# A change to a kernel

A Trainium2 kernel in raw Bass. Each change is traced through the code before it is run; then its result is given, and at the end why.

## The inputs

From the reference program:

~~~python
D_MODEL = 1024
BATCH = 1
SEQ = 1024
DEPTH = 1
D_POOL = D_MODEL
POOL_WINDOWS = (2, 4, 8, 16)
N_POOL_GROUPS = len(POOL_WINDOWS)
POOL_GROUP = D_POOL // N_POOL_GROUPS
D_REC = D_MODEL
HEAD_DIM = 128
N_REC_HEADS = D_REC // HEAD_DIM
CHUNK = 64
D_MIX = D_POOL + D_REC
D_IN_PROJ = 2 * D_POOL + 4 * D_REC
EPS = 1e-6
kernel_name = "hybrid_pool_hgrn2_parallel_heads"
_drawn_inputs = setup_inputs
def setup_inputs(seed: int = 0) -> dict:
    key = jax.random.key(seed)
    ks = jax.random.split(key, 9)
    f32 = jnp.float32
    return {
        "x": jax.random.normal(ks[0], (BATCH, SEQ, D_MODEL), f32),
        "norm1_g": 1.0 + 0.02 * jax.random.normal(ks[1], (DEPTH, D_MODEL), f32),
        "w_in": jax.random.normal(ks[2], (DEPTH, D_MODEL, D_IN_PROJ), f32) * D_MODEL ** -0.5,
        "pool_w": jax.random.normal(ks[3], (DEPTH, N_POOL_GROUPS, POOL_GROUP, POOL_GROUP), f32) * POOL_GROUP ** -0.5,
        "pool_scale": 1.0 + 0.02 * jax.random.normal(ks[4], (DEPTH, D_POOL), f32),
        "lb_logits": 0.5 * jax.random.normal(ks[5], (DEPTH + 1, D_REC), f32),
        "rec_norm_g": 1.0 + 0.02 * jax.random.normal(ks[6], (DEPTH, D_REC), f32),
        "w_out": jax.random.normal(ks[7], (DEPTH, D_MIX, D_MODEL), f32) * D_MIX ** -0.5,
        "final_norm_g": 1.0 + 0.02 * jax.random.normal(ks[8], (D_MODEL,), f32),
    }
def setup_inputs(seed=0):
    import zlib
    import numpy as np
    out = dict(_drawn_inputs(seed))
    spreads = {}
    factors = {'norm1_g': 3.745,
     'pool_scale': 23.983,
     'rec_norm_g': 60.264,
     'final_norm_g': 8.95,
     'lb_logits': 3.698}
    for name, (base, spread) in spreads.items():
        noise = np.random.default_rng([zlib.crc32(name.encode()), seed]).standard_normal(out[name].shape)
        drawn = base * np.exp(spread * noise) if base else spread * noise
        out[name] = __import__('jax').numpy.asarray(drawn.astype(out[name].dtype))
    for name, factor in factors.items():
        out[name] = (out[name] * factor).astype(out[name].dtype)
    return out
~~~

## The kernel

This version passes the check below. Parts that the changes do not touch are left out, as marked.

~~~python
import concourse.bass as bass
from concourse import mybir
from contextlib import ExitStack
def hybrid_pool_hgrn2_kernel(nc, x, norm1_g, w_in, pool_w, pool_scale, lb_logits,
                             rec_norm_g, w_out, final_norm_g, out):
    f32 = mybir.dt.float32
    f32r = mybir.dt.float32r
    u32 = mybir.dt.uint32
    ALU = mybir.AluOpType
    ACT = mybir.ActivationFunctionType
    AX = mybir.AxisListType
    ds = bass.ds
    P = 128
    T, D = x.shape[1], x.shape[2]
    KT = D // P
    TT = T // P
    HALF = 512
    NH = T // HALF
    C = P
    HC = C // 2
    HEADS = D // P
    GROUPS = pool_w.shape[1]
    PT = D // GROUPS // P
    EPS = 1e-6
    PAD = 16
    BLOCKS = HEADS + GROUPS
    UNITS = 4 * BLOCKS
    SLOTS = HEADS + PT * GROUPS
    OG = 2
    OT = TT // OG
    POOL_IN, POOL_GATE, QC, FC, VC, GC = (k * D for k in range(6))
# ... lines 32 to 35 left out
    out_v = out[0].rearrange("(t p) d -> t p d", p=P)
    ctx = ExitStack()
    with ctx:
        def sb(name, shape, dt=f32):
            return ctx.enter_context(nc.sbuf_tensor(name, shape, dt))
        def sem(name):
            return ctx.enter_context(nc.semaphore(name))
        h_hi = sb("h_hi", [P, KT, T], f32r)
        h_lo = sb("h_lo", [P, KT, T], f32r)
        Y = sb("Y", [P, SLOTS, T])
        w_raw = sb("w_raw", [P, 2, KT * P])
        w_hi = sb("w_hi", [P, 2, KT * P], f32r)
        w_lo = sb("w_lo", [P, 2, KT * P], f32r)
        m_hi = sb("m_hi", [P, T + 2 * PT * P], f32r)
        m_lo = sb("m_lo", [P, T + 2 * PT * P], f32r)
        Qp = sb("Qp", [P, PAD + T])
        Kp = sb("Kp", [P, PAD + T])
        Fp = sb("Fp", [P, PAD + T])
        Gp = sb("Gp", [P, PAD + T])
        Q, K, F, G = (b[:, PAD:PAD + T] for b in (Qp, Kp, Fp, Gp))
        V = sb("V", [P, T])
        X1 = sb("X1", [P, T])
        AT = sb("AT", [P, TT, C])
        S = sb("S", [P, T])
# ... lines 60 to 66 stand in the diff
        eps = sb("eps", [P, 1])
        lbl = sb("lbl", [P, 2, HEADS])
        lbm = sb("lbm", [P, HEADS])
        lb = sb("lb", [P, HEADS])
        omlb = sb("omlb", [P, HEADS])
        rg = sb("rg", [P, HEADS])
        psc = sb("psc", [P, HEADS])
        ss = sb("ss", [P, TT])
        rms = sb("rms", [P, TT])
        rin = sb("rin", [P, TT])
# ... lines 77 to 83 stand in the diff
        grow_loaded = sem("grow_loaded")
        w_loaded = [sem(f"w_loaded{i}") for i in range(2)]
# ... lines 86 to 91 stand in the diff
        consts = sem("consts")
        const_step = sem("const_step")
        ss_ready = sem("ss_ready")
        rms_ready = sem("rms_ready")
        rin_ready = sem("rin_ready")
        xn_ready = sem("xn_ready")
        xT_ready = sem("xT_ready")
        hhi_ready = sem("hhi_ready")
        hlo_ready = sem("hlo_ready")
        lb_step = sem("lb_step")
        lb_exp = sem("lb_exp")
        whi_ready = sem("whi_ready")
        wlo_ready = sem("wlo_ready")
        unit_done = sem("unit_done")
        fsig_ready = sem("fsig_ready")
        qsig_ready = sem("qsig_ready")
        gsig_ready = sem("gsig_ready")
        vT_ready = sem("vT_ready")
# ... lines 110 to 115 stand in the diff
        fk_ready = sem("fk_ready")
        q_ready = sem("q_ready")
        tree = sem("tree")
        state = sem("state")
# ... lines 120 to 125 left out
        kdtr_done = sem("kdtr_done")
        kv_done = sem("kv_done")
        o_done = sem("o_done")
        mean_done = sem("mean_done")
        u_ready = sem("u_ready")
        pool_step = sem("pool_step")
        pool_dd = sem("pool_dd")
        dhi_ready = sem("dhi_ready")
# ... lines 134 to 136 left out
        psig_ready = sem("psig_ready")
        pgate_ready = sem("pgate_ready")
        mix_done = sem("mix_done")
        py_ready = sem("py_ready")
        yhi_ready = sem("yhi_ready")
        ylo_ready = sem("ylo_ready")
        tile_done = sem("tile_done")
        res_ready = sem("res_ready")
# ... lines 145 to 147 left out
        fin_ready = sem("fin_ready")
# ... lines 149 to 163 left out
        RES = [AT[:].rearrange("p c t -> p (c t)"), GATE[:], S[:], SIG[:]]
        @block.gpsimd
        def _(pool):
# ... lines 167 to 173 left out
            pool.affine_select(out=masks[:, 0, :], in_=masks[:, 0, :], compare_op=ALU.is_equal, fill=0.0,
                               base=0, pattern=[[-2, HC]], channel_multiplier=1).then_inc(const_step, 1)
            spans = [(1, 2, 2)] + [(1 + k, 2 * m, m) for k, m in enumerate(LEVELS[:4], 1)]
            for k, pair, width in spans:
                m = pair // 2
                mk = masks[:, k, :].rearrange("p (n m) -> p n m", m=m)
                pool.affine_select(out=mk, in_=mk, compare_op=ALU.is_ge, fill=0.0, base=0,
                                   pattern=[[-pair, HC // m], [0, m]], channel_multiplier=1).then_inc(const_step, 1)
            pool.wait_ge(const_step, 3 + len(spans))
            for k, pair, width in spans:
                m = pair // 2
# ... lines 185 to 201 stand in the diff
                if not first:
                    sp.wait_ge(wlo_ready, n - 1)
                sp.dma_start(w_raw[:, slot, :].rearrange("p (k n) -> p k n", n=P), src).then_inc(w_loaded[slot], 16)
# ... lines 205 to 211 stand in the diff
                    sp.wait_ge(mean_done, HEADS)
                else:
                    sp.wait_ge(pwlo_ready, g)
                sp.dma_start(X1[:, 0:2 * PT * P].rearrange("p (a c n) -> p a c n", a=1, c=PT),
                             pool_w_v[ds(g, 1)].rearrange("a p c n -> p a c n")).then_inc(pw_loaded, 16)
            def load_out_pair(n, row):
                for u in range(2):
                    sp.wait_ge(wlo_ready, n + u - 1)
                    sp.dma_start(w_raw[:, u, :].rearrange("p (a n) -> p a n", a=1),
                                 w_out_v[:, ds(row + u, 1), :]).then_inc(w_loaded[u], 16)
            for t in range(TT):
                sp.dma_start(Y[:, SLOTS - TT + t, :], x_v[t]).then_inc(x_loaded[t], 16)
# ... lines 224 to 235 left out
            for o in range(OG):
                n0 = UNITS + SLOTS * o
                with sp.Fori(0, HEADS // 2) as j:
                    load_out_pair(n0 + 2 * j, (SLOTS - HEADS) + 2 * j)
                if o == 0:
                    sp.wait_ge(py_ready, PT * GROUPS)
                    sp.dma_start(V[:], final_norm_g.partition_broadcast(P)).then_inc(gfin_loaded, 16)
                for t, b in enumerate((Q, K, F, G)):
                    if o:
                        sp.wait_ge(res_ready, OT * (o - 1) + t + 1)
# ... lines 246 to 251 stand in the diff
                act.wait_ge(w_loaded[slot], half_n * 16 + 16)
                if not (isinstance(half_n, int) and half_n == 0):
                    act.wait_ge(unit_done, half_n * 2 + slot - 1)
                act.activation(w_hi[:, slot, :], w_raw[:, slot, :], ACT.Copy).then_inc(whi_ready, 1)
            act.dma_start(S[:], norm1_g.partition_broadcast(P)).then_inc(grow_loaded, 16)
            with nc.allow_non_contiguous_dma("parameters of 4 KB, transposed by the load"):
                act.dma_start(lbl[:], lb_logits.rearrange("l (h p) -> p l h", p=P)).then_inc(params_loaded, 16)
                act.dma_start(rg[:], rec_norm_g[0].rearrange("(h p) -> p h", p=P)).then_inc(params_loaded, 16)
                act.dma_start(psc[:], pool_scale[0].rearrange("(h p) -> p h", p=P)).then_inc(params_loaded, 16)
            def token_rms(t):
# ... lines 262 to 264 left out
                act.activation(X1[:], Y[:, SLOTS - TT + t, :], ACT.Square,
                               accum_out=ss[:, t:t + 1]).then_inc(ss_ready, 1)
                act.wait_ge(ss_ready, t + 1)
                act.activation(rms[:, t:t + 1], ss[:, t:t + 1], ACT.Sqrt, bias=eps[:, 0:1],
                               scale=1.0 / D).then_inc(rms_ready, 1)
            def high_h(t):
                act.wait_ge(xT_ready, t + 1)
# ... lines 272 to 277 stand in the diff
                if t + 2 < TT:
                    token_rms(t + 2)
                high_h(t)
                if t == 2:
                    split_hi(0, 0)
                if t == 4:
                    split_hi(0, 1)
            act.wait_ge(lb_step, 3)
            act.activation(lbl[:], lbl[:], ACT.Exp).then_inc(lb_exp, 1)
            def copy_level(h, j, m):
                act.wait_ge(lvl_done, LVLS * h + j + 1)
                act.wait_ge(at_dve, AD * h + AD)
                for n in range(HC // m):
                    rows = slice(2 * m * n, 2 * m * n + m)
                    act.activation(AT[rows, :, 2 * m * n + m:2 * m * n + 2 * m],
                                   lv(j).rearrange("p (c t) -> p c t", t=HC)[rows, :, m * n:m * n + m],
                                   ACT.Copy).then_inc(at_act, 1)
            def finish_a(h):
                copy_level(h, 7, 64)
                act.wait_ge(unit_done, 4 * h + 4)
                act.wait_ge(q_ready, h + 1)
                act.activation(SIG[:], PJ[1][:], ACT.Sigmoid).then_inc(gsig_ready, 1)
            def finish_b(h):
                act.wait_ge(kdtr_done, h + 1)
# ... lines 302 to 307 stand in the diff
            def head(i, first=False, last=False):
                if not first:
                    finish_a(i - 1)
                    split_hi(2 * i, 1)
                    finish_b(i - 1)
                act.wait_ge(unit_done, 4 * i + 1)
                if not first:
                    act.wait_ge(tree, TS * (i - 1) + 4)
                act.activation(F, PJ[0][:], ACT.Sigmoid).then_inc(fsig_ready, 1)
                split_hi(2 * i + 1, 0)
                if not first:
                    finish_c(i - 1)
                act.wait_ge(unit_done, 4 * i + 2)
                if not first:
                    act.wait_ge(gate_ready, i)
                act.activation(SIG[:], PJ[1][:], ACT.Sigmoid).then_inc(qsig_ready, 1)
# ... lines 324 to 330 stand in the diff
                act.activation(V[:], R[:], ACT.Copy).then_inc(v_ready, 1)
                copy_level(i, 6, 32)
            act.wait_ge(consts, N_CONSTS)
# ... lines 334 to 353 stand in the diff
                    finish_c(HEADS - 1)
                act.wait_ge(pw_loaded, 16 * g + 16)
                if not first:
                    act.wait_ge(mix_done, 2 * g)
                act.activation(m_hi[:, T:], X1[:, 0:2 * PT * P], ACT.Copy).then_inc(pwhi_ready, 1)
# ... lines 359 to 382 stand in the diff
                act.activation(m_hi[:, slot * HALF:(slot + 1) * HALF].rearrange("p (a n) -> p a n", a=1),
                               Y[:, ds(j, 1), o * HALF:(o + 1) * HALF], ACT.Copy).then_inc(yhi_ready, 1)
            def out_pair(o, j):
                y_hi(o, 2 * j, 0)
                split_hi((UNITS + SLOTS * o) // 2 + j, 1)
                y_hi(o, 2 * j + 1, 1)
                split_hi((UNITS + SLOTS * o) // 2 + j + 1, 0)
            def tile_rms(n):
                act.wait_ge(res_ready, n + 1)
                if n:
                    act.wait_ge(fss_ready, n)
                act.activation(X1[:], RES[n % OT], ACT.Square, accum_out=ss[:, n:n + 1]).then_inc(fss_ready, 1)
                act.wait_ge(fss_ready, n + 1)
                act.activation(rms[:, n:n + 1], ss[:, n:n + 1], ACT.Sqrt, bias=eps[:, 0:1],
                               scale=1.0 / D).then_inc(frms_ready, 1)
# ... lines 398 to 410 stand in the diff
                    tile_rms(OT * (o - 1) + 3)
                with act.Fori(1, SLOTS // 2 - 1) as j:
                    out_pair(o, j)
                if o < OG - 1:
                    out_pair(o, SLOTS // 2 - 1)
            y_hi(OG - 1, SLOTS - 2, 0)
            split_hi((UNITS + SLOTS * OG) // 2 - 1, 1)
            y_hi(OG - 1, SLOTS - 1, 1)
            for t in range(OT):
                tile_rms(OT * (OG - 1) + t)
        @block.vector
        def _(dve):
            def split_lo(n, slot):
                dve.wait_ge(whi_ready, n + 1)
                dve.tensor_tensor(w_lo[:, slot, :], w_raw[:, slot, :], w_hi[:, slot, :].bitcast(f32),
# ... lines 426 to 432 stand in the diff
                                         op0=ALU.mult, op1=ALU.mult).then_inc(xn_ready, 1)
            def low_h(t):
                dve.wait_ge(hhi_ready, t + 1)
# ... lines 436 to 446 stand in the diff
                if t + 1 < TT:
                    normalise(t + 1)
                low_h(t)
                if t == 2:
# ... lines 451 to 456 stand in the diff
            dve.reciprocal(omlb[:], lbm[:]).then_inc(lb_step, 1)
            dve.wait_ge(lb_step, 5)
            dve.tensor_tensor(lb[:], lbl[:, 0, :], omlb[:], ALU.mult).then_inc(lb_step, 1)
            dve.wait_ge(lb_step, 6)
            dve.tensor_scalar(omlb[:], lb[:], -1.0, 1.0, ALU.mult, ALU.add).then_inc(lb_step, 1)
            dve.wait_ge(lb_step, 7)
            def column(b, i):
                return b[:, ds(i, 1)]
            def tree_stage(h, k, m):
                for b, half in ((K, 0), (Q, 1)):
                    other = seg_total(m).rearrange("p (n two) -> p n two", two=2)[:, :, 1 - half:2 - half]
                    dve.tensor_tensor(pair_half(b, m, half), pair_half(b, m, half),
                                      other.to_broadcast([P, T // (2 * m), m]), ALU.mult).then_inc(tree, 1)
# ... lines 470 to 481 left out
            def finish_b(h):
# ... lines 483 to 485 left out
                dve.tensor_tensor(GATE[:], PJ[1][:], SIG[:], ALU.mult).then_inc(gate_ready, 1)
                dve.wait_ge(kv_done, h + 1)
                dve.tensor_copy(S[:, C:2 * C], R[:, 0:C]).then_inc(state, 1)
                for c in range(1, TT - 1):
                    dve.wait_ge(state, (TT - 1) * h + c)
                    o = GOFF[C] + c
                    dve.scalar_tensor_tensor(out=S[:, (c + 1) * C:(c + 2) * C], in0=S[:, c * C:(c + 1) * C],
                                             scalar=G[:, o:o + 1], in1=R[:, c * C:(c + 1) * C],
                                             op0=ALU.mult, op1=ALU.add).then_inc(state, 1)
                dve.wait_ge(sq_ready, h + 1)
# ... lines 496 to 501 stand in the diff
                dve.wait_ge(orin_ready, h + 1)
                dve.tensor_tensor(Y[:, ds(h, 1), :].rearrange("p a t -> p (a t)"), GATE[:], S[:],
                                  ALU.mult).then_inc(y_ready, 1)
            def head(i, first=False):
                if not first:
# ... lines 507 to 510 left out
                dve.tensor_scalar(F, F, column(omlb, i), column(lb, i), ALU.mult, ALU.add).then_inc(fk_ready, 1)
                dve.wait_ge(fk_ready, 2 * i + 1)
                dve.tensor_scalar(K, F, -1.0, 1.0, ALU.mult, ALU.add).then_inc(fk_ready, 1)
# ... lines 514 to 547 left out
            steps = [0]
# ... lines 549 to 551 left out
            def pooled(g, c, u):
                w = 2 << g
                dve.wait_ge(u_ready, 2 * g + c + 1)
                if g or c:
                    dve.wait_ge(dlo_ready, 2 * g + c)
                bufs = [Gp, Qp]
                src = u
                for k in range(g + 1):
                    dst = bufs[k % 2]
                    sh = 1 << k
                    done(dve.tensor_tensor(dst[:, PAD:], src[:, PAD:], src[:, PAD - sh:PAD + T - sh], ALU.add))
                    dve.wait_ge(pool_step, steps[0])
                    src = dst
                n = w - 1
                done(dve.tensor_tensor(fix[:, 0:n], src[:, PAD:PAD + n], rcount[:, 0:n], ALU.mult))
                dve.wait_ge(pool_step, steps[0])
                done(dve.scalar_tensor_tensor(out=Q, in0=src[:, PAD:], scalar=1.0 / w, in1=u[:, PAD:],
                                              op0=ALU.mult, op1=ALU.subtract))
                dve.wait_ge(pool_step, steps[0])
                dve.tensor_tensor(Q[:, 0:n], fix[:, 0:n], u[:, PAD:PAD + n], ALU.subtract).then_inc(pool_dd, 1)
# ... lines 572 to 596 stand in the diff
                pooled(g, 0, Kp)
                dve.wait_ge(pwhi_ready, g + 1)
# ... lines 599 to 616 stand in the diff
                dve.tensor_tensor(m_lo[:, cols].rearrange("p (a n) -> p a n", a=1),
                                  Y[:, ds(j, 1), o * HALF:(o + 1) * HALF],
                                  m_hi[:, cols].bitcast(f32).rearrange("p (a n) -> p a n", a=1),
                                  ALU.subtract).then_inc(ylo_ready, 1)
            def out_pair(o, j):
                n = UNITS + SLOTS * o + 2 * j
                y_lo(o, 2 * j, 0)
                split_lo(n + 1, 1)
                y_lo(o, 2 * j + 1, 1)
# ... lines 626 to 638 stand in the diff
                dve.wait_ge(frms_ready, n + 1)
                dve.reciprocal(rin[:, n:n + 1], rms[:, n:n + 1]).then_inc(frin_ready, 1)
                dve.wait_ge(frin_ready, n + 1)
                dve.wait_ge(gfin_loaded, 16)
# ... lines 643 to 663 stand in the diff
            y_lo(OG - 1, SLOTS - 2, 0)
            split_lo(UNITS + SLOTS * OG - 1, 1)
            y_lo(OG - 1, SLOTS - 1, 1)
            n0 = OT * (OG - 1)
            for t in range(OT):
                residual(n0 + t)
# ... lines 670 to 673 left out
        def _(pe):
            def steps(slot, lo, hi, halves=range(NH)):
                for k in range(lo, hi):
                    cols = slice(k * P, (k + 1) * P)
                    for a, b, first, last in ((w_hi, h_hi, True, False), (w_hi, h_lo, False, False),
                                              (w_lo, h_hi, False, True)):
                        for h in halves:
                            mm = pe.matmul(PJ[slot][:, h * HALF:(h + 1) * HALF], a[:, slot, cols],
                                           b[:, k, h * HALF:(h + 1) * HALF],
                                           start=(k == 0 and first), stop=(k == KT - 1 and last),
                                           skip_group_check=True)
                if hi == KT and halves[-1] == NH - 1:
                    mm.then_inc(unit_done, 1)
            def chunk(b, c):
                return b[:, c * C:(c + 1) * C]
            def level(h, j):
# ... lines 690 to 703 left out
                for c in range(TT):
                    mm = pe.matmul(lv(j)[:, c * HC:(c + 1) * HC], chunk(K, c), pair_half(chunk(Q, c), m, which),
                                   start=True, stop=True)
                mm.then_inc(lvl_done, 1)
            def v_transposes(h):
# ... lines 709 to 711 left out
                for c in range(TT):
                    mm = pe.transpose(chunk(R, c), chunk(X1, c), ident[:])
                mm.then_inc(vtr_done, 1)
            def k_transposes(h):
                pe.wait_ge(tree, TS * h + TS)
                pe.wait_ge(v_ready, h + 1)
                for c in range(TT):
                    mm = pe.transpose(chunk(R, c), chunk(K, c), ident[:])
                mm.then_inc(kdtr_done, 1)
            def outer_products(h):
                pe.wait_ge(kd_ready, h + 1)
                for c in range(TT):
                    mm = pe.matmul(chunk(R, c), chunk(X1, c), chunk(V, c), start=True, stop=True)
                mm.then_inc(kv_done, 1)
            def readout(h):
                pe.wait_ge(at_dve, AD * h + AD)
                pe.wait_ge(at_act, AA * h + AA)
                pe.wait_ge(state, (TT - 1) * (h + 1))
                for c in range(TT):
                    mm = pe.matmul(chunk(R, c), chunk(V, c), AT[:, c, :], start=True, stop=(c == 0))
                    if c:
# ... lines 733 to 742 stand in the diff
                if t >= 2:
                    pe.wait_ge(hlo_ready, t - 1)
                for k in range(KT):
                    mm = pe.transpose(XT[t % 2][:, k * P:(k + 1) * P],
                                      Y[:, SLOTS - TT + t, k * P:(k + 1) * P], ident[:])
# ... lines 748 to 763 stand in the diff
            def units_01(i, finished):
                pe.wait_ge(wlo_ready, 4 * i + 1)
                pe.wait_ge(vT_ready, finished + 1)
                steps(0, 0, 2)
                k_transposes(finished)
                steps(0, 2, 4)
                outer_products(finished)
                steps(0, 4, 7)
                readout(finished)
# ... lines 773 to 781 stand in the diff
                else:
                    units_01(i, i - 1)
                pe.wait_ge(wlo_ready, 4 * i + 3)
                pe.wait_ge(fsig_ready, i + 1)
                steps(0, 0, 2)
# ... lines 787 to 792 left out
                pe.wait_ge(wlo_ready, 4 * i + 4)
# ... lines 794 to 808 left out
            def mix(g, c):
# ... lines 810 to 812 left out
                for d, dst in enumerate((LV, R)):
                    cols = slice(T + c * PT * P + d * P, T + c * PT * P + (d + 1) * P)
                    for h in range(NH):
                        tok = slice(h * HALF, (h + 1) * HALF)
                        for k, (a, b) in enumerate(((m_hi, m_hi), (m_hi, m_lo), (m_lo, m_hi))):
                            mm = pe.matmul(dst[:, tok], a[:, cols], b[:, tok], start=(c == 0 and k == 0),
                                           stop=(c == PT - 1 and k == 2), skip_group_check=True)
                mm.then_inc(mix_done, 1)
            def group(g, first=False):
                i = g + HEADS
                if first:
# ... lines 824 to 870 stand in the diff
            for o in range(OG):
                n0 = UNITS + SLOTS * o
                out_unit(o, n0, 0, first=True)
                out_unit(o, n0 + 1, 1)
# ... lines 875 to 882 stand in the diff
    import concourse.bacc as _bacc
    from concourse import mybir as _mybir
    from concourse.bass_utils import run_bass_kernel_spmd as _run
    nc = _bacc.Bacc("TRN2", target_bir_lowering=False, num_devices=1)
# ... lines 887 to 896 left out
~~~

## The check

Each version is built for the chip and then run in the instruction-level simulator with its race detector on. The run must end, and the outputs must be finite and agree with the reference within bounds. A version can fail by a data race, a semaphore race, a deadlock, NaN or inf, wrong values, a read of memory that it has not written, or a refusal by the build. The simulator fills memory that was never written with NaN and refuses most reads of bytes that still belong to an earlier tile.

## Change 1, to the kernel above

~~~diff
--- before.py
+++ after.py
@@ -60,7 +60,7 @@
         GATE = sb("GATE", [P, T])
         SIG = sb("SIG", [P, T])
         ident = sb("ident", [P, P])
-        mean_w = sb("mean_w", [P, P])
+        mean_w = sb("mean_w", [P, P], f32r)
         masks = sb("masks", [P, 6, HC])
         rcount = sb("rcount", [P, PAD])
         fix = sb("fix", [P, PAD])
@@ -77,7 +77,7 @@
         PJ = [ctx.enter_context(nc.psum_tensor(f"PJ{i}", [P, T], f32)) for i in range(2)]
         LV = ctx.enter_context(nc.psum_tensor("LV", [P, T], f32))
         R = ctx.enter_context(nc.psum_tensor("R", [P, T], f32))
-        BANKS = [PJ[0], PJ[1], LV, R]
+        BANKS = [PJ[0], LV, PJ[1], R]
         XT = [LV, R]
         x_loaded = [sem(f"x_loaded{t}") for t in range(TT)]
         params_loaded = sem("params_loaded")
@@ -86,6 +86,7 @@
         pw_loaded = sem("pw_loaded")
         xres_loaded = [sem(f"xres_loaded{t}") for t in range(OT)]
         gfin_loaded = sem("gfin_loaded")
+        early_stored = [sem(f"early_stored{t}") for t in range(OT)]
         out_stored = [sem(f"out_stored{t}") for t in range(OT)]
         eps_ready = sem("eps_ready")
         ident_ready = sem("ident_ready")
@@ -110,6 +111,8 @@
         v_ready = sem("v_ready")
         kd_ready = sem("kd_ready")
         sq_ready = sem("sq_ready")
+        sqhi_ready = sem("sqhi_ready")
+        sqlo_ready = sem("sqlo_ready")
         orms_ready = sem("orms_ready")
         at_act = sem("at_act")
         at_dve = sem("at_dve")
@@ -185,17 +188,17 @@
                 mk = masks[:, k, :].rearrange("p (n m) -> p n m", m=m)
                 pool.affine_select(out=mk, in_=mk, compare_op=ALU.is_ge, fill=0.0, base=width - 1,
                                    pattern=[[pair, HC // m], [0, m]], channel_multiplier=-1).then_inc(consts, 1)
-            pool.memset(mean_w[:], 1.0 / P).then_inc(consts, 1)
+            pool.memset(mean_w[:].bitcast(f32), 1.0 / P).then_inc(consts, 1)
             pool.memset(AT[:], 0.0).then_inc(consts, 1)
             for b in (Qp, Kp, Fp, Gp):
                 pool.memset(b[:, 0:PAD], 0.0).then_inc(consts, 1)
             for t in range(PAD):
                 pool.memset(rcount[:, t:t + 1], 1.0 / (t + 1)).then_inc(consts, 1)
-            for n in range(TT):
+            for n in range(TT - OT):
                 pool.wait_ge(fin_ready, n + 1)
-                pool.dma_start(out_v[n], RES[n % OT]).then_inc(out_stored[n % OT], 16)
+                pool.dma_start(out_v[n], RES[n % OT]).then_inc(early_stored[n % OT], 16)
             for t in range(OT):
-                pool.wait_ge(out_stored[t], 16 * OG)
+                pool.wait_ge(early_stored[t], 16 * (OG - 1))
         @block.sync
         def _(sp):
             def load_unit(n, slot, src, first=False):
@@ -205,7 +208,7 @@
             def load_head_unit(i, u, first=False):
                 load_unit(4 * i + u, u % 2, w_in_v[:, :, ds((FC, QC, VC, GC)[u] + i * P, P)], first)
             def load_group(g):
-                for u, (base, c) in enumerate(((POOL_IN, 0), (POOL_GATE, 0), (POOL_IN, 1), (POOL_GATE, 1))):
+                for u, (base, c) in enumerate(((POOL_IN, 0), (POOL_IN, 1), (POOL_GATE, 0), (POOL_GATE, 1))):
                     load_unit(4 * (HEADS + g) + u, u % 2, w_in_v[:, :, ds(base + c * P + g * (PT * P), P)])
             def load_pool_w(g):
                 if isinstance(g, int) and g == 0:
@@ -246,6 +249,11 @@
                     sp.dma_start(b, x_v[OT * o + t]).then_inc(xres_loaded[t], 16)
                 with sp.Fori(0, (SLOTS - HEADS) // 2) as j:
                     load_out_pair(n0 + HEADS + 2 * j, 2 * j)
+            for t in range(OT):
+                sp.wait_ge(fin_ready, TT - OT + t + 1)
+                sp.dma_start(out_v[TT - OT + t], RES[t]).then_inc(out_stored[t], 16)
+            for t in range(OT):
+                sp.wait_ge(out_stored[t], 16)
         @block.scalar
         def _(act):
             def split_hi(half_n, slot):
@@ -272,6 +280,8 @@
                 act.activation(h_hi[:, :, t * P:(t + 1) * P], XT[t % 2][:].rearrange("p (k n) -> p k n", n=P),
                                ACT.Copy).then_inc(hhi_ready, 1)
             act.wait_ge(eps_ready, 1)
+            act.activation(rms[:, 0:1], eps[:, 0:1], ACT.Sqrt).then_inc(rms_ready, 1)
+            act.wait_ge(rms_ready, 1)
             token_rms(0)
             token_rms(1)
             for t in range(TT):
@@ -302,6 +312,8 @@
                 act.activation(X1[:], R[:], ACT.Copy).then_inc(kd_ready, 1)
                 act.wait_ge(o_done, h + 1)
                 act.activation(X1[:], R[:], ACT.Square).then_inc(sq_ready, 1)
+                act.wait_ge(sq_ready, h + 1)
+                act.activation(m_hi[:, 0:T], X1[:], ACT.Copy).then_inc(sqhi_ready, 1)
             def finish_c(h):
                 act.wait_ge(mean_done, h + 1)
                 act.activation(S[:], LV[:], ACT.Sqrt, bias=eps[:, 0:1]).then_inc(orms_ready, 1)
@@ -324,7 +336,7 @@
                 split_hi(2 * i + 1, 1)
                 act.wait_ge(unit_done, 4 * i + 3)
                 if not first:
-                    act.wait_ge(mean_done, i)
+                    act.wait_ge(sqlo_ready, i)
                 act.activation(X1[:], PJ[0][:], ACT.Copy).then_inc(vT_ready, 1)
                 split_hi(2 * i + 2, 0)
                 act.wait_ge(vtr_done, i + 1)
@@ -334,20 +346,20 @@
             head(0, first=True)
             with act.Fori(1, HEADS) as i:
                 head(i)
+            def second_gate(g):
+                act.wait_ge(unit_done, 4 * (HEADS + g) + 4)
+                act.wait_ge(pgate_ready, 2 * g + 1)
+                act.activation(SIG[:], PJ[1][:], ACT.Sigmoid).then_inc(psig_ready, 1)
             def group(g, first=False):
                 i = g + HEADS
                 if first:
                     finish_a(HEADS - 1)
                 else:
-                    act.wait_ge(unit_done, 4 * i)
-                    act.wait_ge(pgate_ready, 2 * g - 1)
-                    act.activation(SIG[:], PJ[1][:], ACT.Sigmoid).then_inc(psig_ready, 1)
+                    second_gate(g - 1)
                 split_hi(2 * i, 1)
                 if first:
                     finish_b(HEADS - 1)
                 act.wait_ge(unit_done, 4 * i + 1)
-                if first:
-                    act.wait_ge(kdtr_done, HEADS)
                 act.activation(K, PJ[0][:], ACT.Copy).then_inc(u_ready, 1)
                 split_hi(2 * i + 1, 0)
                 if first:
@@ -359,24 +371,21 @@
                 act.wait_ge(pool_dd, 2 * g + 1)
                 act.activation(m_hi[:, 0:T], Q, ACT.Copy).then_inc(dhi_ready, 1)
                 act.wait_ge(unit_done, 4 * i + 2)
+                act.activation(F, PJ[1][:], ACT.Copy).then_inc(u_ready, 1)
+                split_hi(2 * i + 1, 1)
+                act.wait_ge(mix_done, 2 * g + 1)
+                act.wait_ge(pool_dd, 2 * g + 2)
+                act.activation(m_hi[:, 0:T], Q, ACT.Copy).then_inc(dhi_ready, 1)
+                act.wait_ge(unit_done, 4 * i + 3)
                 if first:
                     act.wait_ge(gate_ready, HEADS)
                 else:
                     act.wait_ge(pgate_ready, 2 * g)
-                act.activation(SIG[:], PJ[1][:], ACT.Sigmoid).then_inc(psig_ready, 1)
-                split_hi(2 * i + 1, 1)
-                act.wait_ge(unit_done, 4 * i + 3)
-                act.activation(F, PJ[0][:], ACT.Copy).then_inc(u_ready, 1)
+                act.activation(SIG[:], PJ[0][:], ACT.Sigmoid).then_inc(psig_ready, 1)
                 split_hi(2 * i + 2, 0)
-                act.wait_ge(pool_dd, 2 * g + 2)
-                act.wait_ge(mix_done, 2 * g + 1)
-                act.activation(m_hi[:, 0:T], Q, ACT.Copy).then_inc(dhi_ready, 1)
             group(0, first=True)
             with act.Fori(1, GROUPS) as g:
                 group(g)
-            act.wait_ge(unit_done, UNITS)
-            act.wait_ge(pgate_ready, 2 * GROUPS - 1)
-            act.activation(SIG[:], PJ[1][:], ACT.Sigmoid).then_inc(psig_ready, 1)
             def y_hi(o, j, slot):
                 act.wait_ge(consts, N_CONSTS)
                 act.wait_ge(unit_done, UNITS + SLOTS * o + j - 1)
@@ -398,13 +407,17 @@
             act.wait_ge(mix_done, 2 * GROUPS)
             for o in range(OG):
                 if o == 0:
-                    out_pair(0, 0)
+                    y_hi(0, 0, 0)
+                    second_gate(GROUPS - 1)
+                    split_hi(UNITS // 2, 1)
+                    y_hi(0, 1, 1)
+                    split_hi(UNITS // 2 + 1, 0)
                     act.wait_ge(py_ready, PT * GROUPS)
                 else:
                     y_hi(o, 0, 0)
                     split_hi((UNITS + SLOTS * o) // 2, 1)
+                    y_hi(o, 1, 1)
                     tile_rms(OT * (o - 1))
-                    y_hi(o, 1, 1)
                     tile_rms(OT * (o - 1) + 1)
                     split_hi((UNITS + SLOTS * o) // 2 + 1, 0)
                     tile_rms(OT * (o - 1) + 2)
@@ -426,7 +439,7 @@
                                   ALU.subtract).then_inc(wlo_ready, 1)
             def normalise(t):
                 xt = Y[:, SLOTS - TT + t, :]
-                dve.wait_ge(rms_ready, t + 1)
+                dve.wait_ge(rms_ready, t + 2)
                 dve.reciprocal(rin[:, t:t + 1], rms[:, t:t + 1]).then_inc(rin_ready, 1)
                 dve.wait_ge(rin_ready, t + 1)
                 dve.scalar_tensor_tensor(out=xt, in0=xt, scalar=rin[:, t:t + 1], in1=S[:],
@@ -436,11 +449,6 @@
                 cols = slice(t * P, (t + 1) * P)
                 dve.tensor_tensor(h_lo[:, :, cols], XT[t % 2][:].rearrange("p (k n) -> p k n", n=P),
                                   h_hi[:, :, cols].bitcast(f32), ALU.subtract).then_inc(hlo_ready, 1)
-            dve.wait_ge(params_loaded, 48)
-            dve.tensor_tensor(lbm[:], lbl[:, 0, :], lbl[:, 1, :], ALU.max).then_inc(lb_step, 1)
-            dve.wait_ge(lb_step, 1)
-            for r in range(2):
-                dve.tensor_tensor(lbl[:, r, :], lbl[:, r, :], lbm[:], ALU.subtract).then_inc(lb_step, 1)
             dve.wait_ge(grow_loaded, 16)
             normalise(0)
             for t in range(TT):
@@ -451,6 +459,11 @@
                     split_lo(0, 0)
                 if t == 4:
                     split_lo(1, 1)
+            dve.wait_ge(params_loaded, 48)
+            dve.tensor_tensor(lbm[:], lbl[:, 0, :], lbl[:, 1, :], ALU.max).then_inc(lb_step, 1)
+            dve.wait_ge(lb_step, 1)
+            for r in range(2):
+                dve.tensor_tensor(lbl[:, r, :], lbl[:, r, :], lbm[:], ALU.subtract).then_inc(lb_step, 1)
             dve.wait_ge(lb_exp, 1)
             dve.tensor_tensor(lbm[:], lbl[:, 0, :], lbl[:, 1, :], ALU.add).then_inc(lb_step, 1)
             dve.wait_ge(lb_step, 4)
@@ -496,6 +509,8 @@
                 dve.wait_ge(gate_ready, h + 1)
                 dve.scalar_tensor_tensor(out=GATE[:], in0=R[:], scalar=column(rg, h), in1=GATE[:],
                                          op0=ALU.mult, op1=ALU.mult).then_inc(oy_ready, 1)
+                dve.wait_ge(sqhi_ready, h + 1)
+                dve.tensor_tensor(m_lo[:, 0:T], X1[:], m_hi[:, 0:T].bitcast(f32), ALU.subtract).then_inc(sqlo_ready, 1)
             def finish_c(h):
                 dve.wait_ge(orms_ready, h + 1)
                 dve.reciprocal(S[:], S[:]).then_inc(orin_ready, 1)
@@ -572,25 +587,27 @@
             def low_dd(g, c):
                 dve.wait_ge(dhi_ready, 2 * g + c + 1)
                 dve.tensor_tensor(m_lo[:, 0:T], Q, m_hi[:, 0:T].bitcast(f32), ALU.subtract).then_inc(dlo_ready, 1)
-            def pool_out(g):
-                n = HEADS + PT * g
+            def first_out(g):
+                dve.wait_ge(mix_done, 2 * g + 2)
+                dve.wait_ge(pgate_ready, 2 * g + 1)
+                dve.scalar_tensor_tensor(out=Y[:, HEADS + PT * g, :], in0=LV[:], scalar=psc[:, PT * g:PT * g + 1],
+                                         in1=GATE[:], op0=ALU.mult, op1=ALU.mult).then_inc(py_ready, 1)
+            def second_out(g):
                 dve.wait_ge(psig_ready, 2 * g + 2)
                 dve.tensor_tensor(S[:], PJ[1][:], SIG[:], ALU.mult).then_inc(pgate_ready, 1)
-                dve.wait_ge(mix_done, 2 * g + 2)
-                dve.scalar_tensor_tensor(out=Y[:, n, :], in0=LV[:], scalar=psc[:, PT * g:PT * g + 1], in1=GATE[:],
+                dve.wait_ge(pgate_ready, 2 * g + 2)
+                dve.scalar_tensor_tensor(out=Y[:, HEADS + PT * g + 1, :], in0=R[:],
+                                         scalar=psc[:, PT * g + 1:PT * g + 2], in1=S[:],
                                          op0=ALU.mult, op1=ALU.mult).then_inc(py_ready, 1)
-                dve.wait_ge(pgate_ready, 2 * g + 2)
-                dve.scalar_tensor_tensor(out=Y[:, n + 1, :], in0=R[:], scalar=psc[:, PT * g + 1:PT * g + 2],
-                                         in1=S[:], op0=ALU.mult, op1=ALU.mult).then_inc(py_ready, 1)
             for g in range(GROUPS):
                 i = HEADS + g
                 if g == 0:
                     finish_a(HEADS - 1)
-                split_lo(4 * i + 1, 1)
-                if g == 0:
+                    split_lo(4 * i + 1, 1)
                     finish_b(HEADS - 1)
                 else:
-                    pool_out(g - 1)
+                    second_out(g - 1)
+                    split_lo(4 * i + 1, 1)
                 split_lo(4 * i + 2, 0)
                 if g == 0:
                     finish_c(HEADS - 1)
@@ -599,18 +616,18 @@
                 dve.tensor_tensor(m_lo[:, T:], X1[:, 0:2 * PT * P], m_hi[:, T:].bitcast(f32),
                                   ALU.subtract).then_inc(pwlo_ready, 1)
                 low_dd(g, 0)
+                split_lo(4 * i + 3, 1)
+                pooled(g, 1, Fp)
+                dve.wait_ge(mix_done, 2 * g + 1)
+                low_dd(g, 1)
                 dve.wait_ge(psig_ready, 2 * g + 1)
                 if g == 0:
                     dve.wait_ge(y_ready, HEADS)
                 else:
                     dve.wait_ge(py_ready, 2 * g)
-                dve.tensor_tensor(GATE[:], PJ[1][:], SIG[:], ALU.mult).then_inc(pgate_ready, 1)
-                split_lo(4 * i + 3, 1)
-                pooled(g, 1, Fp)
+                dve.tensor_tensor(GATE[:], PJ[0][:], SIG[:], ALU.mult).then_inc(pgate_ready, 1)
                 split_lo(4 * i + 4, 0)
-                dve.wait_ge(mix_done, 2 * g + 1)
-                low_dd(g, 1)
-            pool_out(GROUPS - 1)
+                first_out(g)
             def y_lo(o, j, slot):
                 cols = slice(slot * HALF, (slot + 1) * HALF)
                 dve.wait_ge(yhi_ready, SLOTS * o + j + 1)
@@ -626,13 +643,13 @@
                 split_lo(n + 2, 0)
             def residual(n):
                 t = n % OT
-                if t < OT - 1:
+                if t < OT - 1 or n == TT - 1:
                     dve.wait_ge(tile_done, (OT - 1) * (n // OT) + t + 1)
                 else:
                     dve.wait_ge(unit_done, UNITS + SLOTS * (n // OT + 1))
                 dve.wait_ge(xres_loaded[t], 16 * (n // OT) + 16)
                 if n >= OT:
-                    dve.wait_ge(out_stored[t], 16 * (n // OT))
+                    dve.wait_ge(early_stored[t], 16 * (n // OT))
                 dve.tensor_tensor(RES[t], BANKS[t][:], (Q, K, F, G)[t], ALU.add).then_inc(res_ready, 1)
             def finish_tile(n):
                 t = n % OT
@@ -643,21 +660,32 @@
                 dve.scalar_tensor_tensor(out=RES[t], in0=RES[t], scalar=rin[:, n:n + 1], in1=V[:],
                                          op0=ALU.mult, op1=ALU.mult).then_inc(fin_ready, 1)
             for o in range(OG):
+                n = UNITS + SLOTS * o
                 if o == 0:
-                    out_pair(0, 0)
-                else:
-                    n0, n = OT * (o - 1), UNITS + SLOTS * o
+                    y_lo(0, 0, 0)
+                    second_out(GROUPS - 1)
+                    split_lo(n + 1, 1)
+                    y_lo(0, 1, 1)
+                    split_lo(n + 2, 0)
+                else:
+                    n0 = OT * (o - 1)
                     y_lo(o, 0, 0)
                     residual(n0)
                     residual(n0 + 1)
+                    residual(n0 + 2)
                     split_lo(n + 1, 1)
-                    residual(n0 + 2)
+                    residual(n0 + 3)
                     y_lo(o, 1, 1)
-                    residual(n0 + 3)
                     split_lo(n + 2, 0)
-                    for t in range(OT):
-                        finish_tile(n0 + t)
-                with dve.Fori(1, SLOTS // 2 - 1) as j:
+                    finish_tile(n0)
+                    y_lo(o, 2, 0)
+                    split_lo(n + 3, 1)
+                    finish_tile(n0 + 1)
+                    y_lo(o, 3, 1)
+                    split_lo(n + 4, 0)
+                    finish_tile(n0 + 2)
+                    finish_tile(n0 + 3)
+                with dve.Fori(1 if o == 0 else 2, SLOTS // 2 - 1) as j:
                     out_pair(o, j)
                 if o < OG - 1:
                     out_pair(o, SLOTS // 2 - 1)
@@ -733,10 +761,11 @@
                         mm = pe.matmul(chunk(R, c), chunk(S, c), chunk(Q, c), start=False, stop=True)
                 mm.then_inc(o_done, 1)
             def means(h):
-                pe.wait_ge(sq_ready, h + 1)
+                pe.wait_ge(sqlo_ready, h + 1)
                 for k in range(NH):
-                    mm = pe.matmul(LV[:, k * HALF:(k + 1) * HALF], mean_w[:], X1[:, k * HALF:(k + 1) * HALF],
-                                   start=True, stop=True)
+                    tok = slice(k * HALF, (k + 1) * HALF)
+                    pe.matmul(LV[:, tok], mean_w[:], m_hi[:, tok], start=True, stop=False)
+                    mm = pe.matmul(LV[:, tok], mean_w[:], m_lo[:, tok], start=False, stop=True)
                 mm.then_inc(mean_done, 1)
             def x_transposes(t):
                 pe.wait_ge(xn_ready, t + 1)
@@ -748,16 +777,18 @@
                 mm.then_inc(xT_ready, 1)
             def first_units():
                 pe.wait_ge(ident_ready, 1)
-                for t in range(TT // 2):
+                for t in range(TT // 2 + 1):
                     x_transposes(t)
-                for slot in range(2):
-                    pe.wait_ge(wlo_ready, slot + 1)
-                    if slot == 0:
-                        pe.wait_ge(hlo_ready, TT // 2)
-                    steps(slot, 0, KT // 2, [0])
-                    x_transposes(TT // 2 + 2 * slot)
-                    steps(slot, KT // 2, KT, [0])
-                    x_transposes(TT // 2 + 2 * slot + 1)
+                pe.wait_ge(wlo_ready, 1)
+                pe.wait_ge(hlo_ready, TT // 2)
+                steps(0, 0, 4, [0])
+                x_transposes(5)
+                steps(0, 4, 8, [0])
+                x_transposes(6)
+                pe.wait_ge(wlo_ready, 2)
+                steps(1, 0, 4, [0])
+                x_transposes(7)
+                steps(1, 4, 8, [0])
                 pe.wait_ge(hlo_ready, TT)
                 for slot in range(2):
                     steps(slot, 0, KT, [1])
@@ -773,9 +804,9 @@
                 steps(0, 7, 8)
                 pe.wait_ge(wlo_ready, 4 * i + 2)
                 pe.wait_ge(gate_ready, finished + 1)
-                steps(1, 0, 1)
+                steps(1, 0, 2)
                 means(finished)
-                steps(1, 1, 8)
+                steps(1, 2, 8)
             def head(i, first=False):
                 if first:
                     first_units()
@@ -824,47 +855,50 @@
                     units_01(i, HEADS - 1)
                 else:
                     pe.wait_ge(wlo_ready, 4 * i + 1)
-                    pe.wait_ge(u_ready, 2 * g)
+                    pe.wait_ge(pgate_ready, 2 * g - 1)
                     steps(0, 0, KT)
                     pe.wait_ge(wlo_ready, 4 * i + 2)
                     pe.wait_ge(pgate_ready, 2 * g)
                     steps(1, 0, KT)
                 pe.wait_ge(wlo_ready, 4 * i + 3)
                 pe.wait_ge(u_ready, 2 * g + 1)
-                steps(0, 0, 4)
+                steps(0, 0, 3)
                 if first:
                     pe.wait_ge(y_ready, HEADS)
                 else:
                     pe.wait_ge(py_ready, 2 * g)
                 mix(g, 0)
-                steps(0, 4, 8)
+                steps(0, 3, 8)
                 pe.wait_ge(wlo_ready, 4 * i + 4)
-                pe.wait_ge(pgate_ready, 2 * g + 1)
-                steps(1, 0, 8)
+                pe.wait_ge(u_ready, 2 * g + 2)
+                steps(1, 0, 4)
                 mix(g, 1)
+                steps(1, 4, 8)
             group(0, first=True)
             with pe.Fori(1, GROUPS) as g:
                 group(g)
+            def out_tile(t, slot, first, last):
+                tok = slice(slot * HALF + t * P, slot * HALF + (t + 1) * P)
+                for k, (a, b) in enumerate(((m_hi, w_hi), (m_hi, w_lo), (m_lo, w_hi))):
+                    for h in range(D // HALF):
+                        cols = slice(h * HALF, (h + 1) * HALF)
+                        mm = pe.matmul(BANKS[t][:, cols], a[:, tok], b[:, slot, cols],
+                                       start=(first and k == 0), stop=(last and k == 2),
+                                       skip_group_check=True)
+                return mm
+            def bank_free(o, t):
+                if o:
+                    pe.wait_ge(res_ready, OT * (o - 1) + t + 1)
+                else:
+                    pe.wait_ge(*((pgate_ready, 2 * GROUPS - 1), (py_ready, 2 * GROUPS - 1),
+                                 (pgate_ready, 2 * GROUPS), (py_ready, 2 * GROUPS))[t])
             def out_unit(o, n, slot, first=False, last=False):
                 pe.wait_ge(wlo_ready, n + 1)
                 pe.wait_ge(ylo_ready, n - UNITS + 1)
                 for t in range(OT):
                     if first:
-                        if o:
-                            pe.wait_ge(res_ready, OT * (o - 1) + t + 1)
-                        elif t == 0:
-                            pe.wait_ge(u_ready, 2 * GROUPS)
-                        elif t == 1:
-                            pe.wait_ge(pgate_ready, 2 * GROUPS)
-                        else:
-                            pe.wait_ge(py_ready, 2 * GROUPS - 3 + t)
-                    tok = slice(slot * HALF + t * P, slot * HALF + (t + 1) * P)
-                    for k, (a, b) in enumerate(((m_hi, w_hi), (m_hi, w_lo), (m_lo, w_hi))):
-                        for h in range(D // HALF):
-                            cols = slice(h * HALF, (h + 1) * HALF)
-                            mm = pe.matmul(BANKS[t][:, cols], a[:, tok], b[:, slot, cols],
-                                           start=(first and k == 0), stop=(last and k == 2),
-                                           skip_group_check=True)
+                        bank_free(o, t)
+                    mm = out_tile(t, slot, first, last)
                     if last and t < OT - 1:
                         mm.then_inc(tile_done, 1)
                 mm.then_inc(unit_done, 1)
@@ -875,8 +909,14 @@
                 with pe.Fori(1, SLOTS // 2 - 1) as j:
                     out_unit(o, n0 + 2 * j, 0)
                     out_unit(o, n0 + 2 * j + 1, 1)
-                out_unit(o, n0 + SLOTS - 2, 0)
-                out_unit(o, n0 + SLOTS - 1, 1, last=True)
+                if o < OG - 1:
+                    out_unit(o, n0 + SLOTS - 2, 0)
+                    out_unit(o, n0 + SLOTS - 1, 1, last=True)
+            pe.wait_ge(wlo_ready, UNITS + SLOTS * OG)
+            pe.wait_ge(ylo_ready, SLOTS * OG)
+            for t in range(OT):
+                out_tile(t, 0, False, False)
+                out_tile(t, 1, False, True).then_inc(tile_done, 1)
 _INS = ['x', 'norm1_g', 'w_in', 'pool_w', 'pool_scale', 'lb_logits', 'rec_norm_g', 'w_out', 'final_norm_g']
 def kernel(**inputs):
     import numpy as _np
~~~

### Trace

1. Hunks in diff order.
- `mean_w` becomes f32r.
- `BANKS` swaps LV and PJ1.
- New semaphores: `early_stored`, `sqhi_ready`, `sqlo_ready`.
- Pool memsets `mean_w` through a bitcast and stores only tiles 0..3. SP stores tiles 4..7.
- `load_group` order becomes IN0, IN1, GATE0, GATE1.
- ACT gains a dummy Sqrt and a copy of X1 to `m_hi`. Its group body and tail are reordered.
- DVE moves the lb block, adds an `m_lo` write and splits `pool_out` in two. The output loop is reordered.
- PE gets two-term means, a new first-unit order, new group waits, and a final unit pair without `unit_done`.

2. Dummy Sqrt. It writes `rms[:, 0:1]` and raises `rms_ready` to 1, and ACT waits for 1. `token_rms(0)` then brings it to 2. `normalise(t)` now waits `t + 2`, so t=0 needs 2 and t=7 needs 9, out of 1+8 in all. The input `eps` is covered by `eps_ready`. The counts agree.

3. Does moving the lb block stall ACT? ACT reaches `act.wait_ge(lb_step, 3)` only after its eight `high_h`. DVE needs `hhi_ready` 8 for `low_h(7)`, which ACT gives before that wait. The lb_step counts still run 1, 3, then Exp. No cycle arises.

4. First units. PE transposes t=0..4, where t=4 waits `hlo_ready` 3. Next it waits `wlo_ready` 1 (DVE after `low_h(2)`) and `hlo_ready` 4, and `steps(0, 0, 4, [0])` reads tokens 0..511, which are tiles 0..3. Transposes 5 and 6 wait 4 and 5. `wlo_ready` 2 comes from `split_lo(1, 1)` after `low_h(4)`, which needs only transpose 4. Transpose 7 waits 6. Half 1 follows `hlo_ready` 8. This closes.

5. Means. ACT squares into X1, waits `sq_ready`, copies to `m_hi[:, 0:T]` and raises `sqhi_ready`. DVE subtracts into `m_lo` and raises `sqlo_ready`. PE waits `sqlo_ready, h + 1`.
Could head h overwrite `m_hi` while means(h-1) reads it? ACT's `finish_c(h-1)` waited `mean_done, h`, and DVE's waited `orms_ready`, which follows it. X1's next write waits `sqlo_ready, i`; the pool-weight load into X1 waits `mean_done, HEADS`.
Each half is one bank, with `start=True` first and `start=False` second, so the accumulation is the one the Trainium skill describes for `first_mm`. 1/128 is exact in f32r.

6. Can DVE wait for `sqhi_ready` too early? By then it already waited `sq_ready, h + 1`, and ACT has only its own wait before the copy. PE's means stand after `readout`, so the square does not depend on them.

7. Is `mean_w[:].bitcast(f32)` as a memset target legal? It is an fp32 memset of SBUF by Pool, allowed by engine and memory. Whether the builder objects to an f32r operand written through an fp32 view, the Trainium skill does not say. No printed line refuses it; this remains a small doubt.

8. Group PSUM on PE, with i = 8+g. Unit 0 of g≥1 writes PJ0 after `pgate_ready, 2g-1`, the DVE read of gate 0 of g-1. Unit 1 writes PJ1 after `2g`, the read of gate 1. Unit 2 takes PJ0 after `u_ready, 2g+1`, unit 3 takes PJ1 after `2g+2`. The copies read PJ0 into K, PJ1 into F, and the sigmoids read PJ0 then PJ1, matching the new load order.

9. Group 0 and a middle trip, g=2 (i=10), for deadlock. ACT in g=2: `second_gate(1)` waits `unit_done` 40 and `pgate_ready` 3, `split_hi(20, 1)`, `unit_done` 41, K, `split_hi(21, 0)`, pool weights, `pool_dd` 5, `m_hi`, `unit_done` 42, F, `split_hi(21, 1)`, `mix_done` 5, `pool_dd` 6, `m_hi`.
DVE: `second_out(1)`, split_lo 41 and 42, pooled 0, `low_dd`, split_lo 43, pooled 1, `mix_done` 5, `low_dd`, `psig_ready` 5, GATE, split_lo 44, `first_out`.
PE's mix(2,0) stands inside unit 2, needing split_lo 42 and the first `low_dd`, both earlier. mix(2,1) stands inside unit 3, needing split_lo 43 and the second `low_dd`, neither waiting on unit 3. No cycle appears.

10. Removed `kdtr_done, HEADS` before K: `finish_b(HEADS - 1)` begins with `act.wait_ge(kdtr_done, h + 1)`, which is 8. The removed wait was redundant.

11. SIG, GATE, S. SIG for gate 0 waits `pgate_ready, 2g`, for gate 1 `2g+1`, each the last read. GATE is rewritten after `py_ready, 2g`. S in `second_out(g)` is rewritten after DVE has passed `py_ready, 2g`, or `y_ready` 8 for g=0. R is read by `second_out(g)` before mix(g+1,0), which waits `py_ready, 2g+2`.

12. Entry to the output. ACT: `y_hi(0,0,0)` after `mix_done` 8, `second_gate(3)` on `unit_done` 48 and `pgate_ready` 7. DVE: y_lo, then `second_out(3)` on `psig_ready` 8. `bank_free`: PJ0 at pgate 7, LV at py 7, PJ1 at pgate 8, R at py 8. These are exactly the last readers under the swapped `BANKS`.

13. Output o=1 head. DVE: residuals 0..2 on `tile_done` 1..3, split_lo 65, residual 3 on `unit_done` 64, y_lo 1, split_lo 66. The last needs ACT past `tile_rms(1)` and `unit_done` 65; unit 64 needs wlo 65, ylo 17 and `res_ready` 1..4, all given. `y_lo(1,2,0)` needs ACT past `tile_rms(3)`, which needs `res_ready` 4. split_lo 67 and 68 need `unit_done` 66 and 67, fed by ylo 18 and 19. The Fori from 2 to 6 continues at ylo index 4. No tile is skipped.

14. Final pair. Does anyone wait for the dropped `unit_done`? After j=6 the count is 78. ACT's tail needs 77 for slot 14, `39*2+1-1` = 78 for split 79, and 78 for slot 15. PE waits wlo 80 and ylo 32, both reached. `tile_done` 4..7 matches `3*1 + t + 1`, including n=7.

15. Stores. `early_stored[t]` gets one 16; residual n≥4 waits 16. SP waits `fin_ready` 5..8, single-store semaphores, then 16 each. Counts are in full sixteens, as the skill requires for DMA completion. The DVE tail after the last residuals is partly left out.

16. Weighing: no wait without its increment and no unordered buffer reuse was found. The riskiest new access is X1 and `m_hi`/`m_lo` reuse around the means, closed by `act.wait_ge(sqlo_ready, i)` and `mean_done`. The remaining doubt is the builder's view of the f32 memset of `mean_w`. A pass is expected.

Verdict before the run: it passes the check (chance of passing: 80 in 100).

### Result

The version passed the check.

## Why change 1 passed

A near version failed with a data race:

~~~text
RaceCondition: Single-core race (core 0)
READ(h_hi) without proper synchronization with prior op WRITE(h_hi) which is Activation instruction #22, but this READ is only synchronized with Activation instructions through #19.
Prior Instruction I-401 : ACT Activation wait:S[xT_ready]>=4 out=[dt.float32r@h_hi_set+384:[[8192, 128], [1024, 8], [1, 128]]] in=[dt.float32@R_set:[[1024, 128], [1, 1024]], 0, 1, 0] func=ActivationFunctionType.Copy  update:S[hhi_ready]++1
[cut]
~~~

From that version to this one:

~~~diff
--- before.py
+++ after.py
@@ -87,4 +87,5 @@
         xres_loaded = [sem(f"xres_loaded{t}") for t in range(OT)]
         gfin_loaded = sem("gfin_loaded")
+        early_stored = [sem(f"early_stored{t}") for t in range(OT)]
         out_stored = [sem(f"out_stored{t}") for t in range(OT)]
         eps_ready = sem("eps_ready")
@@ -196,5 +197,7 @@
             for n in range(TT - OT):
                 pool.wait_ge(fin_ready, n + 1)
-                pool.dma_start(out_v[n], RES[n % OT]).then_inc(out_stored[n % OT], 16)
+                pool.dma_start(out_v[n], RES[n % OT]).then_inc(early_stored[n % OT], 16)
+            for t in range(OT):
+                pool.wait_ge(early_stored[t], 16 * (OG - 1))
         @block.sync
         def _(sp):
@@ -251,5 +254,5 @@
                 sp.dma_start(out_v[TT - OT + t], RES[t]).then_inc(out_stored[t], 16)
             for t in range(OT):
-                sp.wait_ge(out_stored[t], 16 * OG)
+                sp.wait_ge(out_stored[t], 16)
         @block.scalar
         def _(act):
@@ -647,5 +650,5 @@
                 dve.wait_ge(xres_loaded[t], 16 * (n // OT) + 16)
                 if n >= OT:
-                    dve.wait_ge(out_stored[t], 16 * (n // OT))
+                    dve.wait_ge(early_stored[t], 16 * (n // OT))
                 dve.tensor_tensor(RES[t], BANKS[t][:], (Q, K, F, G)[t], ALU.add).then_inc(res_ready, 1)
             def finish_tile(n):
@@ -778,4 +781,5 @@
                     x_transposes(t)
                 pe.wait_ge(wlo_ready, 1)
+                pe.wait_ge(hlo_ready, TT // 2)
                 steps(0, 0, 4, [0])
                 x_transposes(5)
~~~

The easiest place to break is the rewritten `first_units`. `steps(0, 0, 4, [0])` reads `h_hi` and `h_lo` over tokens 0 to 511, tiles 0 to 3.

The waits before it reach less far. `x_transposes(4)` waits `hlo_ready` 3, which covers tiles 0 to 2. `wlo_ready` 1 follows `split_hi(0, 0)`, issued after `high_h(2)`.

`pe.wait_ge(hlo_ready, TT // 2)` demands 4. `low_h(3)` itself waits `hhi_ready` 4, so one wait covers both halves of tile 3. The kernel before the change held the same wait under `if slot == 0:`.

The near version lacks that line. Its message names the unordered write: `xT_ready` >= 4 and `h_hi_set+384`, which is 3 * 128, tile 3. ACT order fits: `split_hi(0, 0)` as #19, the two activations of `token_rms(5)`, then `high_h(3)` as #22. The message cuts off the reader; a PE matmul of these steps is likely.

The deciding rule comes from the code and the message: the read needs a wait reaching the tile's own write. The architecture page of the Trainium skill agrees that engines synchronise only through semaphores.

The trace in hindsight. The forecast was right. Step 4 decided it: it set `hlo_ready` 4 before a read of tiles 0..3, though it did not say that the other waits reach only tile 2. Step 16 ranked the `m_hi`/`m_lo` reuse as riskiest, while the near run shows `h_hi` one line from a race.

Step 9 leaned on the left-out waits of `mix`, and step 15 noted a partly left-out DVE tail. The pass settles, for build and simulator, step 7's doubt about `mean_w[:].bitcast(f32)`. A chip was not run.

To carry over. When a change reorders the first matmuls among the transposes that feed them, list the tiles that each matmul's columns span and check that some wait reaches the last of those tiles, for the high and the low half alike.
